# A change to a kernel

A Trainium2 kernel in raw Bass. Each change is traced through the code before it is run; then its result is given, and at the end why.

## The inputs

From the reference program:

~~~python
D_MODEL = 1024
BATCH = 1
SEQ = 512
DEPTH = 2
N_MIXERS = 3
HEAD_DIM = 64
DIFF_HEADS = D_MODEL // (2 * HEAD_DIM)
ATTN_QBLOCK = 128
DIL_HEADS = D_MODEL // HEAD_DIM
DIL_PATTERNS = ((128, 1), (512, 4), (2048, 16))
DIL_QBLOCK = 64
RWKV_HEADS = D_MODEL // HEAD_DIM
DECAY_LORA = 64
AAA_LORA = 64
GATE_LORA = 128
MEM_LEN = 256
XATT_HEADS = 4
D_FF = 2816
CONV_WIDTH = 3
ALPHA = (2 * DEPTH) ** 0.25
BETA = (8 * DEPTH) ** -0.25
LN_EPS = 1e-5
GN_EPS = 64e-5
NEG_INF = -1e30
N_A = len(range(0, DEPTH, N_MIXERS))
N_B = len(range(1, DEPTH, N_MIXERS))
N_C = len(range(2, DEPTH, N_MIXERS))
DEPTH_2 = 1
CHUNK = 64
GLA_HEADS = 4
GLA_DK = 64
GLA_DV = 128
GLA_GATE_RANK = 16
GLA_TAU = 16.0
ATT_HEADS = 8
ATT_DH = 64
IDX_HEADS = 8
IDX_DH = 32
TOPK_MAX = 256
Q_BLOCK = CHUNK
REL_BUCKETS = 32
REL_MAX_DIST = 128
N_GROUPS = 4
EXPERTS_PER_GROUP = 8
N_EXPERTS = N_GROUPS * EXPERTS_PER_GROUP
EXPERT_TOPK = 2
D_EXPERT = 128
EPS = 1e-6
GLA_QK_W = GLA_HEADS * GLA_DK
def setup_inputs(seed=0):
    out = dict(first_inputs(seed))
    for name, value in second_inputs(seed + 1).items():
        if name != "x":
            out[name + "_2"] = value
    return out
def setup_inputs(seed=0):
    import zlib
    import numpy as np
    out = dict(_drawn_inputs(seed))
    spreads = {}
    factors = {'diff_lambda': 5.7,
     'diff_subln': 3.174,
     'ffn_conv_b': 3.189,
     'g_gla_2': 10.674,
     'g_q_2': 8.0,
     'g_k_2': 8.0,
     'b_rg_2': 26.809,
     'b_re_2': 17.576,
     'rel_bias_2': 4.168,
     'g_ffn_2': 2.86}
    for name, (base, spread) in spreads.items():
        noise = np.random.default_rng([zlib.crc32(name.encode()), seed]).standard_normal(out[name].shape)
        drawn = base * np.exp(spread * noise) if base else spread * noise
        out[name] = jnp.asarray(drawn.astype(out[name].dtype))
    for name, factor in factors.items():
        out[name] = (out[name] * factor).astype(out[name].dtype)
    return out
~~~

## The kernel

This version passes the check below. Parts that the changes do not touch are left out, as marked.

~~~python
import math
from contextlib import ExitStack
import numpy as np
import concourse.bass as bass
from concourse import mybir
F32 = mybir.dt.float32
F32R = mybir.dt.float32r
I32 = mybir.dt.int32
ALU = mybir.AluOpType
ACT = mybir.ActivationFunctionType
AX_X = mybir.AxisListType.X
P = 128
T = 512
TT = T // P
# ... lines 15 to 19 left out
UC = 256
# ... lines 21 to 35 left out
DIFF_SLOPES = [2.0 ** -(h + 1) for h in range(DIFF_H)]
SLOPES = [2.0 ** (-8.0 * (h + 1) / DIL_H) for h in range(DIL_H)]
# ... lines 38 to 42 left out
class Lin:
    def __init__(self, base, step=0, reg=None):
        self.base, self.step, self.reg = base, step, reg
    def __add__(self, k):
        return Lin(self.base + k, self.step, self.reg)
    def __mul__(self, k):
        return Lin(self.base * k, self.step * k, self.reg)
    def half(self):
        assert self.step % 2 == 0
        return Lin(self.base // 2, self.step // 2, self.reg)
    @property
    def v(self):
        return self.base if self.reg is None or self.step == 0 else self.reg * self.step + self.base
    def at(self):
        return slice(self.base, self.base + 1) if self.reg is None or self.step == 0 else bass.ds(self.v, 1)
# ... lines 58 to 94 left out
def program(nc, a, out):
    with ExitStack() as ctx:
        base = (nc.sbuf_base + 31) // 32 * 32
        def at(name, kb, shape, dt=F32):
            return nc.alloc_sbuf_tensor_at(name, shape, dt, offset=base + int(kb * 1024))
# ... lines 100 to 102 left out
        xh = at("xh", 16, [P, KC, T], F32R)
        xl = at("xl", 32, [P, KC, T], F32R)
# ... lines 105 to 120 left out
        A0 = 146
# ... lines 122 to 145 left out
        x_k = at("x_k", A0 + 24, [P, KC, M])
        x_v = at("x_v", A0 + 32, [P, 2, D])
        x_q = at("x_q", 114, [P, KC, T])
        next_v = at("next_v", 110, [P, 2, 2, UC])
        x_pt = at("x_pt", A0 + 40, [P, 8, T])
        x_e = [at(f"x_e{n}", kb, [P, 4 * M]) for n, kb in enumerate((A0, A0 + 4, 106, 110))]
        f_c = at("f_c", A0, [P, 2, T])
        f_g = at("f_g", A0 + 4, [P, 2, T])
        f_y = at("f_y", A0 + 24, [P, 2, T])
        i_q = at("i_q", A0, [P, 2, T])
        i_k = at("i_k", A0 + 4, [P, T])
        i_mask_of = at("i_mask_of", A0 + 9, [P, TT * (TT + 1) // 2 * P])
        s_k = at("s_k", A0 + 14, [P, TT, T])
        s_q = at("s_q", A0 + 22, [P, TT, T])
        q_n4 = at("q_n4", A0 + 38, [P, 2, TT, T])
        s_v = at("s_v", A0 + 30, [P, TT, T])
# ... lines 162 to 168 stand in the diff
        walpha = at("walpha", 205, [P, UC])
        sm_t = at("sm_t", A0 + 14, [P, T])
        e_z = at("e_z", A0, [P, KC, T])
        e_tok = at("e_tok", A0 + 16, [P, TT, D])
        rt_t = at("rt_t", 110, [36, T])
        route = at("route", 112, [P, ROUTE])
        m_lg = at("m_lg", A0 + 48, [P, TT, 36])
        m_rb = at("m_rb", A0 + 48.75, [P, 36])
        m_tmp = at("m_tmp", A0 + 49, [P, TT, GROUPS, PER_GROUP])
        m_e = at("m_e", A0 + 49.5, [P, 5, TT, PER_GROUP])
        m_g = at("m_g", A0 + 50.25, [P, 16, TT])
        m_oh = at("m_oh", A0 + 50.5, [P, 3, TT, GROUPS])
        p_w = at("p_w", A0 + 50.75, [P, 192])
        p_row = at("p_row", A0 + 51.5, [P, TT], I32)
        p_group = at("p_group", A0 + 51.75, [P, 3], I32)
        e_cw = at("e_cw", A0 + 52, [P, TILES, PER_GROUP + 1])
# ... lines 185 to 213 left out
        i_r = at("i_r", 142, [P, 2, T])
        ps = ctx.enter_context(nc.psum_tensor("ps", [P, 8, T], F32))
# ... lines 216 to 243 left out
        U_QI, U_SM, U_QA, U_KA, U_VA, U_RA, U_QB, U_KB, U_VB, U_GA, U_GB, U_BR, U_OUT, U_RT = (
# ... lines 245 to 249 left out
        drained = [sem("drained0"), sem("drained1")]
# ... lines 251 to 270 left out
        sm_done, wi_tr, wi_s, i_qk, i_relu, i_acc, i_cut, i_mask, i_edge = (
            sem(n) for n in ("sm_done", "wi_tr", "wi_s", "i_qk", "i_relu", "i_acc", "i_cut",
# ... lines 273 to 286 left out
        e_hi, e_lo, e_done, e_xtr, e_xhi, e_xlo, e_silu, e_prod, e_htr, e_hhi, e_hlo = (
            sem("e_" + n) for n in ("hi", "lo", "done", "xtr", "xhi", "xlo", "silu", "prod", "htr", "hhi", "hlo"))
# ... lines 289 to 295 left out
        def dil_units(pg, j):
# ... lines 297 to 301 left out
            group = pg // 2 + 1
            if pg % 2 == 0:
                return [(Lin(U_ATT[1] + first), None, 0, group)]
            return [(Lin(U_ATT[1] + first + k), None, k + 1, group) for k in range(2)]
# ... lines 306 to 365 left out
        def emptied(eng, u):
            eng.wait_ge(drained[slot_of(u)], (u.half() * 2 + 2).v)
# ... lines 368 to 383 left out
        def _(sp):
# ... lines 385 to 454 left out
            def dil_load(u, pg, p, group):
                if group is None:
                    pair(u, lqkv, 3 * p * D + pg * P, (3 * p + 1) * D + pg * P)
                else:
                    square(u, lqkv, (3 * p + 2) * D + group * UC)
            for n, unit in enumerate(dil_first()):
                dil_load(*unit)
# ... lines 462 to 470 left out
            for pg, j in DIL_STEPS:
                for unit in dil_units(pg, j):
                    dil_load(*unit)
# ... lines 474 to 479 left out
            square(Lin(U_QA), w_in, C_QA)
# ... lines 481 to 484 left out
            square(Lin(U_KA), w_in, C_KA)
# ... lines 486 to 494 left out
            for n, (u, col) in enumerate(((U_QB, C_QB), (U_KB, C_KB), (U_VB, C_VB))):
# ... lines 496 to 525 left out
            def expert_weights(v, group):
                kind, g, half = EXPERT_UNITS[v]
                m, first = v % RAWS, group * PER_GROUP + g % PAIRS * 2
# ... lines 529 to 640 left out
        def _(act):
            def high(u, n=UC):
                s = slot_of(u)
                if u.step == 0 and u.base >= UNITS:
                    return
                act.wait_ge(raw_in[s], (u.half() * 32 + 32).v)
                if u.base >= 2:
                    act.wait_ge(chunk_done, (u * 2 + -2).v)
                act.activation(wh[:, s, 0:4, 0:n], raw[:, s, 0:4, 0:n], ACT.Copy).then_inc(hi_done, 1)
                act.activation(wh[:, s, 4:8, 0:n], raw[:, s, 4:8, 0:n], ACT.Copy).then_inc(hi_done, 1)
            def bank(j):
                return ps[:, j]
            def done(u, j):
                act.wait_ge(chunk_done, (u * 2 + (j + 1)).v)
            def copy_half(u, j, dst, func=ACT.Copy, scale=1.0):
                done(u, j)
                act.activation(dst(j), bank(j), func, scale=scale).then_inc(drained[slot_of(u)], 1)
            def copy_out(u, dst, func=ACT.Copy, scale=1.0):
                copy_half(u, 0, dst, func, scale)
                high(u + 2)
                copy_half(u, 1, dst, func, scale)
# ... lines 662 to 664 left out
            for c in range(KC):
                act.wait_ge(rows_landed[c // 2], 16)
                act.activation(xh[:, c], X[:, c], ACT.Copy).then_inc(xh_ready, 1)
                if c == 1:
                    high(Lin(0))
            high(Lin(1))
# ... lines 671 to 673 left out
            act.activation(subln8, par[:, 0, R_SUBLN:R_SUBLN + 1], ACT.Copy, scale=1 - LAMBDA_INIT)
# ... lines 675 to 680 left out
            def diff_store(u, role, j):
                g = u.base // 3
                copy_half(u, j, lambda j: (d_q, d_k)[role][:, g % 2, j],
                          scale=1.0 if role else 1 / DIFF_SLOPES[2 * g + j])
            def diff_exp(n):
# ... lines 686 to 689 left out
                for c in range(2):
                    act.activation((d_e, d_e1)[c][:, n % 3], d_t[:, b, c], ACT.Exp, bias=negm[:, b, c:c + 1],
                                   scale=0.125 * DIFF_SLOPES[h], accum_out=sums[:, b, c:c + 1]).then_inc(d_exp, 1)
# ... lines 693 to 699 left out
            def diff_head(h, stage):
# ... lines 701 to 708 left out
                elif stage == 1:
# ... lines 710 to 712 left out
                    act.activation(ps[:, 3], mean[:], ACT.Exp, scale=-0.5).then_inc(d_ln, 1)
                else:
                    act.wait_ge(d_on, h + 1)
                    act.activation(ps[:, 3], t2[:, 0], ACT.Copy, scale=subln8).then_inc(d_z, 1)
                    act.wait_ge(d_z, h + 1)
                    act.activation(ah[:, h], ps[:, 3], ACT.Copy).then_inc(ah_ready, 1)
            def diff_step(n):
                if n < DIFF_ITEMS:
                    diff_exp(n)
                    for u, role, q in diff_units(n):
                        if q == 1 and role < 2:
                            diff_store(u, role, 0)
                        if q == 3:
                            done(u, 1)
                            high(u + 2)
# ... lines 728 to 735 left out
            for u in range(3):
                if u < 2:
                    diff_store(Lin(u), u, 0)
                done(Lin(u), 1)
                high(Lin(u + 2))
# ... lines 741 to 747 left out
            def dil_project(u, pg, p, group):
                if group is None:
                    copy_half(u, 0, lambda j: l_q[:, pg % 2, p], scale=inv_slope[:, pg:pg + 1])
                    done(u, 1)
                    high(u + 2)
                    copy_half(u, 1, lambda j: l_k[:, pg % 2, p])
                else:
                    done(u, 1)
                    high(u + 2)
            def dil_exp(n, hd):
                m = n % 2
                act.wait_ge(l_negm, 2 * n + hd + 1)
                act.activation(l_e(n, hd), l_e(n, hd), ACT.Exp, bias=negm[:, hd, m:m + 1],
                               scale=0.125 * SLOPES[2 * (n // TT) + hd], accum_out=sums[:, hd, m:m + 1]
# ... lines 762 to 770 left out
            def dil_step(n, units):
# ... lines 772 to 785 left out
                for k, (u, pg, p, group) in enumerate(units):
                    if k == 0 and group is None:
                        copy_half(u, 0, lambda j: l_q[:, pg % 2, p], scale=inv_slope[:, pg:pg + 1])
                    if k == 0 and n >= 2:
                        dil_copy(n - 2, 2)
                    done(u, 1)
                    high(u + 2)
                    if group is None:
                        copy_half(u, 1, lambda j: l_k[:, pg % 2, p])
                if not units:
                    dil_copy(n - 2, 2)
            def next_values_high(half):
                def after(k):
                    u = Lin(U_NEXT_MV[2 * half + k])
                    done(u, 1)
                    high(u + 2)
                return after
            def norm(n, g_row, b_row=None, keep=False, memory=None, values=None):
# ... lines 804 to 818 left out
                act.activation(ps[:, RSTD], rstd[:], ACT.Exp, scale=-0.5).then_inc(ln_act, 1)
                for c in range(KC):
# ... lines 821 to 828 left out
                    if b_row is None:
                        act.activation(z, t2[:, c % 2], ACT.Copy, scale=par[:, 0, g_row + c:g_row + c + 1]
                                       ).then_inc(z_ready, 1)
                    else:
                        act.activation(by_class, as_u_j(t2[:, c % 2]), ACT.Identity,
                                       scale=par[:, 0, g_row + c:g_row + c + 1],
# ... lines 835 to 840 left out
                    else:
                        act.activation(xh[:, c], z, ACT.Copy).then_inc(xh_ready, 1)
# ... lines 843 to 847 left out
            def square_one(u, k, n, j):
                c = k * 2 + j
                act.wait_ge(drained[slot_of(u)], (u.half() * 2 + (j + 1)).v)
                act.wait_ge(acc_q_done, (c + KC * min(n, 6)).v)
                act.activation(t2[:, j:j + 1], X[:, c.at(), :], ACT.Square).then_inc(sq_done, 1)
            def residual(u0, n, early=None):
                def body(u, k):
                    square_one(u, k, n, 0)
                    done(u, 1)
                    high(u + 2)
# ... lines 858 to 863 left out
                done(Lin(u0 + 3), 1)
                high(Lin(u0 + 5))
            def skip(u, k):
                done(u, 1)
                high(u + 2)
# ... lines 869 to 873 left out
            def after_attention(layer):
                n0 = n = 3 * layer
                u0 = U_WO[layer]
                for k in range(2):
                    square_one(Lin(u0 + k), Lin(k), n, 0)
                    done(Lin(u0 + k), 1)
                    high(Lin(u0 + k + 2))
# ... lines 881 to 883 left out
                done(Lin(u0 + 2), 1)
                high(Lin(u0 + 4))
                square_one(Lin(u0 + 2), Lin(2), n, 1)
                squares(Lin(u0 + 3), Lin(3), n)
                done(Lin(u0 + 3), 1)
                high(Lin(u0 + 5))
                u0 = U_MEM[layer]
                def memory_unit(k):
                    u = Lin(u0 + k)
                    done(u, 0)
                    act.activation(x_k[:, 2 * k], bank(0)[:, 0:M], ACT.Copy).then_inc(drained[slot_of(u)], 1)
                    done(u, 1)
                    high(u + 2)
                    act.activation(x_k[:, 2 * k + 1], bank(1)[:, 0:M], ACT.Copy).then_inc(drained[slot_of(u)], 1)
                norm(n, R_LNG + 8 * n, R_LNB + 8 * n, memory=memory_unit)
                def queries(u, k):
                    for j in range(2):
                        done(u, j)
                        if j == 1:
                            high(u + 2)
                        act.activation(x_q[:, (k * 2 + j).at(), :], ps[:, j:j + 1],
                                       ACT.Copy).then_inc(drained[slot_of(u)], 1)
                over(act, U_MQ[layer], 4, queries)
                def cross_exp(i):
                    act.wait_ge(x_negm, TT * layer + i + 1)
                    for h in range(4):
                        at_ = 2048 + 1024 * (i % 2) + h * M
                        act.activation(x_e[i][:, h * M:(h + 1) * M], flat[:, at_:at_ + M], ACT.Exp,
                                       bias=negm[:, i % 2, h:h + 1], scale=1 / 16,
# ... lines 913 to 918 left out
                def values_out(k):
                    if layer == 0:
                        done(Lin(U_MV + k), 1)
                        high(Lin(U_MV + k + 2))
# ... lines 923 to 938 left out
                for part, width in enumerate(HIDDEN_PARTS):
                    def hidden(u, k):
# ... lines 941 to 943 left out
                        done(u, 0)
                        act.activation(f_c[:, b], bank(0), ACT.Identity, scale=w1, bias=bias).then_inc(f_cd, 1)
                        act.wait_ge(drained[s], (u.half() * 2 + 1).v)
                        act.activation(f_g[:, b], f_c[:, b], ACT.Gelu).then_inc(f_gd, 1)
                        done(u, 1)
                        high(u + 2)
                        act.wait_ge(drained[s], (u.half() * 2 + 2).v)
# ... lines 951 to 963 left out
            for unit in dil_first():
                dil_project(*unit)
            for n, (pg, j) in enumerate(DIL_STEPS):
                dil_step(n, dil_units(pg, j))
            for n in range(len(DIL_STEPS) - 2, len(DIL_STEPS)):
                for turn in range(3):
                    dil_copy(n, turn)
            dil_high(KC - 1)
            after_attention(1)
            norm(6, R_GMIX)
            def unit(u, dst, func=ACT.Copy, scale=1.0):
                copy_out(Lin(u), dst, func, scale)
            def pairs_of(x):
                return lambda j: x[:, 2 * j:2 * j + 2, :].rearrange("p t n -> p (t n)")
            unit(U_QI, lambda j: i_q[:, j])
            s = U_SM % 2
            done(Lin(U_SM), 0)
# ... lines 981 to 1000 stand in the diff
                    done(u, j)
                    if j == 1:
                        high(u + 2)
                    act.activation(g_v[:, 2 * j:2 * j + 2, k * UC:(k + 1) * UC],
                                   bank(j).rearrange("p (t n) -> p t n", t=2), ACT.Copy
                                   ).then_inc(drained[slot_of(u)], 1)
            for k in range(2):
                unit(U_RA + k, lambda j: g_r[:, 2 * k + j], ACT.Silu)
            exp_and_ln()
            for j in range(2):
                act.wait_ge(g_mm, j + 1)
                act.activation(pairs_of(g_d)(j), ps[:, 4 + j], ACT.Abs).then_inc(g_abs, 1)
            for j in range(2):
                act.wait_ge(g_abs, 1 + j)
                act.activation(pairs_of(g_d)(j), pairs_of(g_d)(j), ACT.Exp, scale=-1.0).then_inc(g_abs, 1)
            for j in range(2):
# ... lines 1017 to 1030 stand in the diff
                    act.wait_ge(g_ll, h - 1)
                act.activation(zz[:, h % 2], ps[:, 4 + h], ACT.Copy).then_inc(g_sq, 1)
                act.activation(t2[:, h % 2], ps[:, 4 + h], ACT.Square).then_inc(g_sq, 1)
            def gla_rstd(h):
                act.wait_ge(g_st_mm, h + 1)
                if h >= 1:
                    act.wait_ge(g_ln, 2 * h)
                act.activation(mean[:], ps[:, 4 + h], ACT.Ln, bias=eps_rms).then_inc(g_ln, 1)
                act.wait_ge(g_ln, 2 * h + 1)
                if h >= 1:
                    act.wait_ge(g_n, h)
                act.activation(rstd[:], mean[:], ACT.Exp, scale=-0.5).then_inc(g_ln, 1)
            def gla_high(h):
                act.wait_ge(g_y, h + 1)
                act.activation(gh[:, h], zz[:, h % 2], ACT.Copy).then_inc(g_hh, 1)
            gla_squares(0)
            gla_squares(1)
            act.wait_ge(g_o, TT)
# ... lines 1049 to 1057 stand in the diff
            def shared_values(k, j):
                u = Lin(U_VB + k)
                done(u, j)
# ... lines 1061 to 1077 stand in the diff
                shared_values(1, j)
            act.wait_ge(q_mm, 8)
            for n in (1, 0):
                act.activation(q_n4[:, n], ps[:, 4 - 4 * n:8 - 4 * n], ACT.Ln, bias=eps_rms).then_inc(q_ln, 1)
            for n in range(2):
                act.wait_ge(q_ln, 2 - n)
                act.activation(q_n4[:, n], q_n4[:, n], ACT.Exp, scale=-0.5).then_inc(q_ln, 1)
            def shared_exp(n, hd):
                w, m = P * (n % TT + 1), n % 2
                act.wait_ge(s_negm, 2 * n + hd + 1)
                act.activation(s_e(n, hd)[:, 0:w], s_e(n, hd)[:, 0:w], ACT.Exp, bias=negm[:, hd, m:m + 1], scale=0.125,
                               accum_out=sums[:, hd, m:m + 1]).then_inc(s_exp, 1)
            def shared_copy(n, hd):
                w = P * (n % TT + 1)
                act.wait_ge(s_tr, 2 * n + hd + 1)
                if n >= 1:
                    act.wait_ge(s_pv, n)
                act.activation(s_pt[:, hd, 0:w], ps[:, 6 + hd, 0:w], ACT.Copy).then_inc(s_ptr, 1)
            def gate_raw(u, k, j):
                done(u, j)
                if j == 1:
                    high(u + 2)
# ... lines 1100 to 1102 left out
                act.activation(dst, bank(j), ACT.Copy).then_inc(drained[slot_of(u)], 1)
            def gate(u, k, halves=range(2)):
                for j in halves:
                    done(u, j)
                    if j == 1:
                        high(u + 2, P if u.base + 2 >= U_BR else UC)
                    act.activation(gate_b[:, 2 * k + j], bank(j), ACT.Sigmoid).then_inc(drained[slot_of(u)], 1)
# ... lines 1110 to 1125 left out
            def gate_late(k):
                for j in range(2):
                    act.wait_ge(drained[(U_GA + k) % 2], (U_GA + k) // 2 * 2 + j + 1)
# ... lines 1129 to 1135 left out
            def branch(u, k, n=P):
                done(u, 1)
                high(u + 2, n)
                act.wait_ge(b_sum, (k + 1).v)
                act.activation(xh[:, k.at(), :], zz[:, k.base % 2:k.base % 2 + 1, :], ACT.Copy).then_inc(xh_ready, 1)
# ... lines 1141 to 1153 left out
            done(Lin(U_RT), 0)
# ... lines 1155 to 1200 left out
        def _(dve):
            def bank(j):
                return ps[:, j]
            def done(u, j):
                dve.wait_ge(chunk_done, (u * 2 + (j + 1)).v)
# ... lines 1206 to 1210 left out
            for c in range(KC):
                dve.wait_ge(xh_ready, c + 1)
                dve.tensor_tensor(xl[:, c], X[:, c], xh[:, c].bitcast(F32), ALU.subtract).then_inc(xl_ready, 1)
# ... lines 1214 to 1224 left out
            def diff_values(u, j):
                done(u, j)
                dve.tensor_copy(d_v[:, u.base // 3 % 2, 2 * j:2 * j + 2, :], bank(j).rearrange("p (t n) -> p t n", t=2)
                                ).then_inc(drained[slot_of(u)], 1)
# ... lines 1229 to 1275 left out
            def dil_values(u, p, group):
                for j in range(2):
                    done(u, j)
                    dve.tensor_copy(l_v[:, group % 2, p, 2 * j:2 * j + 2, :], bank(j).rearrange("p (t n) -> p t n", t=2)
                                    ).then_inc(drained[slot_of(u)], 1)
# ... lines 1281 to 1304 left out
            def dil_step(n, units):
# ... lines 1306 to 1312 left out
                for u, pg, p, group in units:
                    if group is not None:
                        dil_values(u, p, group)
# ... lines 1316 to 1319 left out
            def scale_input(c, r):
                x_hi, x_lo, out = xh[:, c.at(), :].bitcast(F32), xl[:, c.at(), :].bitcast(F32), X[:, c.at(), :]
# ... lines 1322 to 1327 left out
            def update(u, k, r=None, n=None):
# ... lines 1329 to 1332 left out
                for j in range(2):
# ... lines 1334 to 1337 left out
                    done(u, j)
                    if r == 3:
                        dve.tensor_tensor(by_class(xc), by_class(xc), classes(psum), ALU.add).then_inc(drained[s], 1)
                    else:
                        dve.tensor_tensor(xc, xc, psum, ALU.add).then_inc(drained[s], 1)
                    if n is not None and c.base < KC - 1:
                        last = c.base == KC - 2
                        if n < 6:
                            own(drained[s], u.half() * 2 + (j + 1))
# ... lines 1347 to 1356 left out
            def next_values_copy(half):
                def after(k):
# ... lines 1359 to 1361 left out
                    for j in range(2):
                        done(u, j)
                        dve.tensor_copy(next_v[:, j, k, :], bank(j)[:, 0:UC]).then_inc(drained[slot_of(u)], 1)
                return after
            def norm(n, rms=False, keep=False, values=None):
# ... lines 1367 to 1379 left out
                for c in range(KC + 1):
# ... lines 1381 to 1391 left out
                    if e >= 0 and not keep:
                        dve.wait_ge(xh_ready, KC * event + e + 1)
                        dve.tensor_tensor(xl[:, e], e_z[:, e] if n == 7 else ps[:, 2 + e % 2], xh[:, e].bitcast(F32),
                                          ALU.subtract).then_inc(xl_ready, 1)
            def after_attention(layer):
# ... lines 1397 to 1409 left out
                def cross_values(k):
# ... lines 1411 to 1413 left out
                    for j in range(2):
                        done(u, j)
                        dve.tensor_copy(x_v[:, j, k * UC:(k + 1) * UC], bank(j)[:, 0:UC]
                                        ).then_inc(drained[slot_of(u)], 1)
# ... lines 1418 to 1455 left out
                for part, width in enumerate(HIDDEN_PARTS):
                    def hidden(u, k):
# ... lines 1458 to 1462 left out
                        dve.scalar_tensor_tensor(out=f_c[:, b, 1:T], in0=bank(0)[:, 0:T - 1], scalar=w0,
                                                 in1=f_c[:, b, 1:T], op0=ALU.mult, op1=ALU.add).then_inc(f_left, 1)
                        own(f_left, F + 1)
                        dve.scalar_tensor_tensor(out=f_c[:, b, 0:T - 1], in0=bank(0)[:, 1:T], scalar=w2,
                                                 in1=f_c[:, b, 0:T - 1], op0=ALU.mult, op1=ALU.add
                                                 ).then_inc(drained[s], 1)
                        done(u, 1)
                        dve.wait_ge(f_gd, (F + 1).v)
                        dve.tensor_tensor(f_y[:, b], f_g[:, b], bank(1), ALU.mult).then_inc(drained[s], 1)
# ... lines 1472 to 1482 left out
            for u, pg, p, group in dil_first():
                if group is not None:
                    dil_values(u, p, group)
# ... lines 1486 to 1497 left out
            for m in range(8 * (TT - 1)):
                i, h = m // 8 + 1, m % 8
                w = P * (i + 1)
                dve.wait_ge(i_relu, m + 1)
                if h == 0:
                    dve.tensor_scalar(i_m(i, 0, w), i_r[:, m % 2, 0:w], wi_row[:, i, h:h + 1], None, ALU.mult
                                      ).then_inc(i_acc, 1)
                else:
                    own(i_acc, m)
                    dve.scalar_tensor_tensor(out=i_m(i, 0, w), in0=i_r[:, m % 2, 0:w], scalar=wi_row[:, i, h:h + 1],
                                             in1=i_m(i, 0, w), op0=ALU.mult, op1=ALU.add).then_inc(i_acc, 1)
                if h == 7:
                    own(i_acc, m + 1)
# ... lines 1511 to 1531 left out
            for j in range(2):
                dve.wait_ge(g_ex, j + 1)
                half = slice(2 * j, 2 * j + 2)
                dve.tensor_tensor(g_d[:, half, :], g_d[:, half, :], g_k[:, half, :], ALU.mult).then_inc(g_kd, 1)
# ... lines 1536 to 1547 left out
            def gla_scale(h):
# ... lines 1549 to 1552 left out
                dve.scalar_tensor_tensor(out=z, in0=z, scalar=par[:, 0, R_GGLA:R_GGLA + 1], in1=g_r[:, h],
# ... lines 1554 to 1562 left out
            for n in range(8):
                if n % 4 == 0:
                    dve.wait_ge(q_ln, 3 + n // 4)
                x, row = ((s_q, R_GQ), (s_k, R_GK))[n // 4]
# ... lines 1567 to 1596 left out
            def branch(u, k):
# ... lines 1598 to 1600 left out
                for j in range(2):
                    done(u, j)
                    dve.tensor_tensor(t2[:, j:j + 1], (gate_a, gate_b)[j][:, k.at(), :],
                                      ps[:, j:j + 1], ALU.mult).then_inc(drained[s], 1)
                own(drained[s], u.half() * 2 + 2)
                dve.tensor_tensor(zz[:, b], t2[:, 0], t2[:, 1], ALU.add).then_inc(b_sum, 1)
                dve.wait_ge(xh_ready, (k + (KC * MIXED + 1)).v)
                dve.tensor_tensor(xl[:, k.at(), :], zz[:, b:b + 1], xh[:, k.at(), :].bitcast(F32), ALU.subtract
# ... lines 1609 to 1621 left out
            done(Lin(U_RT), 1)
            dve.tensor_tensor(m_lg[:], bank(1)[:, 0:TT * 36].rearrange("p (t n) -> p t n", t=TT),
                              m_rb[:].unsqueeze(1).to_broadcast([P, TT, 36]), ALU.add).then_inc(drained[U_RT % 2], 1)
            own(drained[U_RT % 2], U_RT + 1)
            dve.sem_inc(drained[U_RT % 2], 1)
# ... lines 1627 to 1733 left out
            def sorted_low(tile, half):
                dve.wait_ge(e_xhi, 2 * tile + half + 1)
                c = slice(4 * half, 4 * half + 4)
# ... lines 1737 to 1751 left out
            def hidden_low(g):
                two = slice(g % PAIRS * 2, g % PAIRS * 2 + 2)
# ... lines 1754 to 1783 left out
        def _(pe):
            def begin(u):
                pe.wait_ge(lo_done, (u + 1).v)
                return slot_of(u)
            def free(u, j):
                if u.base >= 1:
                    before = u + -1
                    pe.wait_ge(drained[slot_of(before)], (before.half() * 2 + (j + 1)).v)
# ... lines 1792 to 1797 left out
            def columns(u, hi, lo, kcs=KC, width=T, ready=None, count=2):
                s = begin(u)
                def product(j, kc):
                    cols = slice(j * P, (j + 1) * P)
                    if kc == 0:
                        free(u, j)
                    mm = triple(ps[:, j, 0:width], wh[:, s, kc, cols], wl[:, s, kc, cols],
                                hi[:, kc], lo[:, kc], kc == 0, kc == kcs - 1)
                    if kc == kcs - 1:
                        mm.then_inc(chunk_done, 1)
                if ready:
                    for kc in range(kcs):
                        ready(kc)
                        for j in range(count):
                            product(j, kc)
                else:
                    for j in range(count):
                        for kc in range(kcs):
                            product(j, kc)
            def rows(u, hi, lo, tiles=TT, bank=0):
                s = begin(u)
                for t in range(tiles):
                    rows_of(u, s, t, hi, lo, TT // tiles, bank)
            def rows_of(u, s, t, hi, lo, halves=1, bank=0):
                j, side = (t // 2, t % 2) if halves == 1 else (t, 0)
                last = side == 2 - halves
                if side == 0 and bank == 0:
                    free(u, j)
                for kc in range(KC):
                    mm = triple(ps[:, bank + j, side * UC:(side + 1) * UC],
                                hi[:, kc, t * P:(t + 1) * P], lo[:, kc, t * P:(t + 1) * P], wh[:, s, kc], wl[:, s, kc],
                                kc == 0, kc == KC - 1)
                if last:
                    mm.then_inc(chunk_done, 1)
            def quarter(u, group, q):
                s = slot_of(u)
                if q == 0:
                    begin(u)
                if group is not None:
                    rows_of(u, s, q, xh, xl)
                    return
                j = q // 2
                cols = slice(j * P, (j + 1) * P)
                if q % 2 == 0:
                    free(u, j)
                for kc in range(4 * (q % 2), 4 * (q % 2) + 4):
                    mm = triple(ps[:, j], wh[:, s, kc, cols], wl[:, s, kc, cols], xh[:, kc], xl[:, kc],
                                kc == 0, kc == KC - 1)
                if q % 2:
                    mm.then_inc(chunk_done, 1)
            def split_ready(event):
                return lambda kc: pe.wait_ge(xl_ready, KC * event + kc + 1)
            def diff_scores(n):
# ... lines 1851 to 1856 left out
                for c in range(2):
                    half = slice(64 * c, 64 * c + 64)
# ... lines 1859 to 1883 left out
            def diff_step(n):
                if n < DIFF_ITEMS:
                    diff_scores(n)
                    for u, role, q in diff_units(n):
                        quarter(u, 0 if role == 2 else None, q)
# ... lines 1889 to 1893 left out
            def differential(ready):
                columns(Lin(0), xh, xl, ready=ready)
                columns(Lin(1), xh, xl)
                rows(Lin(2), xh, xl)
# ... lines 1898 to 1904 left out
            def dil_scores(n):
                j, par_ = n % TT, n // TT % 2
                cols = slice(j * P, (j + 1) * P)
                if n >= 1:
                    pe.wait_ge(l_scored, 4 * n)
                for hd in range(2):
                    part = slice(64 * hd, 64 * hd + 64)
                    pe.matmul(ps[:, 4 + hd], l_q[part, par_, 0, cols], l_k[part, par_, 0, :], start=True, stop=True)
                for p in (1, 2):
                    for hd in range(2):
                        part = slice(64 * hd, 64 * hd + 64)
# ... lines 1916 to 1933 left out
            def dil_mix(n):
                pg, j = n // TT, n % TT
                group = pg // 2 % 2
# ... lines 1937 to 1939 left out
                for k in range(6):
                    for hd in range(2):
                        cols = slice(64 * (2 * (pg % 2) + hd), 64 * (2 * (pg % 2) + hd) + 64)
                        value = l_v[:, group, 0, k, cols] if k < TT else l_v[:, group, k - 3, j, cols]
# ... lines 1944 to 1948 left out
            def dil_step(n, units):
                dil_scores(n)
                for q in range(TT):
                    if units:
                        u, _, _, group = units[0]
                        quarter(u, group, q)
                    if n >= 2 and q < 3:
                        dil_flip(n - 2, q)
                for u, _, _, group in units[1:]:
                    for q in range(TT):
                        quarter(u, group, q)
                if n >= 2:
                    dil_mix(n - 2)
            def dilated(ready):
                for unit, (u, _, _, group) in enumerate(dil_first()):
                    if group is None:
                        columns(u, xh, xl, ready=ready if unit == 0 else None)
                    else:
                        rows(u, xh, xl)
# ... lines 1968 to 1975 left out
            def stats(n):
# ... lines 1977 to 1981 left out
                pe.wait_ge(drained[last % 2], last // 2 * 2 + 2)
# ... lines 1983 to 1985 left out
            def next_value_rows(half):
                for k in range(2):
                    rows(Lin(U_NEXT_MV[2 * half + k]), mh, ml, tiles=2)
            def after_attention(layer):
# ... lines 1990 to 1992 left out
                columns(Lin(u0), ah, al, ready=lambda kc: pe.wait_ge(got, kc + 1))
                columns(Lin(u0 + 1), ah, al)
                columns(Lin(u0 + 2), ah, al)
                columns(Lin(u0 + 3), ah, al)
                pe.wait_ge(ml_done, 4 * (layer + 1))
                stats(n0)
                for k in range(4):
                    columns(Lin(U_MEM[layer] + k), mh, ml, width=M)
                first = split_ready(n0 + 1)
                over(pe, U_MQ[layer], 4, lambda u, k: columns(u, xh, xl, ready=first if k.base == 0 else None))
# ... lines 2003 to 2018 left out
                def values(k):
                    if layer == 0:
                        rows(Lin(U_MV + k), mh, ml, tiles=2)
# ... lines 2022 to 2049 left out
                over(pe, U_MO[layer], 4, lambda u, k: columns(
# ... lines 2051 to 2055 left out
                for part, width in enumerate(HIDDEN_PARTS):
                    first = split_ready(n0 + 2) if part == 0 else None
                    over(pe, u0, width, lambda u, k: columns(u, xh, xl, ready=first if k.base == 0 else None))
                    over(pe, u0 + width, 4, lambda u, k: columns(
# ... lines 2060 to 2068 left out
            after_attention(1)
            def square_stats():
                pe.wait_ge(acc_q_done, KC * 6 + KC)
                pe.matmul(ps[:, SQUARE], mean_d, acc_q[:], start=True, stop=False)
                pe.wait_ge(sq_done, KC * 7 + KC)
                pe.matmul(ps[:, SQUARE], mean_d, t2[:, 1], start=False, stop=True).then_inc(stat_mm, 1)
            for c in range(KC):
                pe.wait_ge(sq_done, KC * 6 + c + 1)
                pe.matmul(ps[:, 5], mean_d, zz[:, c % 2], start=c == 0, stop=c == KC - 1
                          ).then_inc(keep_mm, 1)
            columns(Lin(U_QI), xh, xl, ready=split_ready(6))
            columns(Lin(U_SM), xh, xl, count=1)
            pe.wait_ge(sm_done, 1)
            free(Lin(U_SM), 1)
            pe.matmul(ps[:, 1], rep32[0:32, :], sm_t[0:32, :], start=True, stop=True
                      ).then_inc(chunk_done, 1)
# ... lines 2085 to 2100 stand in the diff
                columns(Lin(U_RA + k), xh, xl)
            pe.wait_ge(i_relu, 8 * (TT - 1))
            pe.wait_ge(wa_in, 48)
            for t in range(TT):
                mm = pe.matmul(ps[:, 4 + t // 2, (t % 2) * UC:(t % 2 + 1) * UC], sm_t[64:81, t * P:(t + 1) * P],
                               walpha[64:81, :], start=True, stop=True)
# ... lines 2107 to 2112 stand in the diff
                               start=True, stop=True)
                if t % 2:
                    mm.then_inc(g_mm, 1)
            for b in range(2):
                for p in range(2):
                    for ch in range(TT):
                        part = slice(64 * b, 64 * b + 64)
# ... lines 2120 to 2126 stand in the diff
                for h in (2 * p, 2 * p + 1):
                    for c in range(8):
                        part = slice(64 * (c % 2), 64 * (c % 2) + 64)
                        mm = pe.matmul(ps[64 * (h % 2):64 * (h % 2) + 64, 4 + 2 * p + c % 2, c // 2 * P:(c // 2 + 1) * P],
# ... lines 2131 to 2137 stand in the diff
                for c in range(8):
                    mm = pe.matmul(ps[:, 4 + h, 64 * c:64 * (c + 1)], g_st[part, h // 2, c, :],
                                   g_q[part, h // 2, 64 * c:64 * (c + 1)], start=True, stop=True)
                mm.then_inc(g_o, 1)
# ... lines 2142 to 2154 stand in the diff
                if n == 4:
                    emptied(pe, Lin(U_VB))
                    emptied(pe, Lin(U_VB + 1))
                pe.matmul(ps[:, (n + 4) % 8], half_mean, q_n4[:, n // 4, n % 4], start=True, stop=True
                          ).then_inc(q_mm, 1)
            def shared_scores(n):
                p, i = n // TT, n % TT
                if i == 0:
                    pe.wait_ge(q_n, 5 + p)
                if n >= 1:
                    pe.wait_ge(s_scored, 2 * n)
                for hd in range(2):
                    part = slice(64 * hd, 64 * hd + 64)
                    pe.matmul(ps[:, 4 + hd, 0:P * (i + 1)], s_q[part, p, i * P:(i + 1) * P], s_k[part, p, 0:P * (i + 1)],
                              start=True, stop=True).then_inc(s_qk, 1)
            def shared_flip(n, hd):
# ... lines 2171 to 2189 left out
            columns(Lin(U_GA), xh, xl)
            for n in range(SHARED_STEPS + 2):
# ... lines 2192 to 2196 left out
                if n < SHARED_STEPS:
                    quarter(Lin(U_GA + 1 + n // 4), None, n % 4)
                else:
                    for q in range(2):
                        quarter(Lin(U_GB + 1), None, 2 * (n - SHARED_STEPS) + q)
                if n >= 2:
                    shared_mix(n - 2)
            for k in range(2, 4):
                columns(Lin(U_GB + k), xh, xl)
            pe.wait_ge(s_ll, TT)
            pe.wait_ge(g_ll, TT)
            def branch(u, k):
                s = begin(u)
# ... lines 2210 to 2218 left out
            over(pe, U_OUT, 4, lambda u, k: columns(u, xh, xl, ready=first if k.base == 0 else None))
            square_stats()
            columns(Lin(U_RT), xh, xl, ready=split_ready(8), count=1)
# ... lines 2222 to 2281 left out
            def down(v, g):
# ... lines 2283 to 2287 left out
                for part in range(2):
                    for e in range(2):
                        cols = slice(e * D + part * T, e * D + (part + 1) * T)
# ... lines 2291 to 2327 left out
def by_chunk(rows):
    return np.ascontiguousarray(rows.reshape(rows.shape[0], KC, P).transpose(2, 1, 0))
def parameters(inputs):
    par = np.zeros((P, 3, P), np.float32)
    for row, name in ((R_LNG, "ln_g"), (R_LNB, "ln_b"), (R_GMIX, "g_mix_2"), (R_GFFN, "g_ffn_2"),
                      (R_SUBLN, "diff_subln"), (R_GGLA, "g_gla_2")):
        rows = inputs[name].reshape(-1, P)
        par[:, 0, row:row + rows.shape[0]] = rows.T
# ... lines 2336 to 2358 left out
~~~

## The check

Each version is built for the chip and then run in the instruction-level simulator with its race detector on. The run must end, and the outputs must be finite and agree with the reference within bounds. A version can fail by a data race, a semaphore race, a deadlock, NaN or inf, wrong values, a read of memory that it has not written, or a refusal by the build. The simulator fills memory that was never written with NaN and refuses most reads of bytes that still belong to an earlier tile.

## Change 1, to the kernel above

~~~diff
--- before.py
+++ after.py
@@ -162,7 +162,7 @@
         g_q = at("g_q", A0 + 38, [P, 2, T])
         g_k = at("g_k", A0 + 42, [P, TT, UC])
         g_v = at("g_v", A0 + 46, [P, TT, T])
-        g_r = at("g_r", A0 + 30, [P, TT, T])
+        g_r = at("g_r", A0, [P, TT, T])
         g_a = at("g_a", 138, [P, TT, UC])
         g_d = at("g_d", 200, [P, TT, UC])
         g_dec = at("g_dec", 204, [P, 2, 8])
@@ -981,20 +981,30 @@
             act.activation(sm_t[0:80, :], ps[0:80, 0, :], ACT.Copy).then_inc(sm_done, 1)
             done(Lin(U_SM), 1)
             high(Lin(U_SM + 2))
-            act.activation(i_k[:], ps[:, 1], ACT.Copy).then_inc(drained[s], 1)
-            act.sem_inc(drained[s], 1)
+            act.activation(i_k[:], ps[:, 1], ACT.Copy).then_inc(drained[s], 2)
             act.wait_ge(wi_tr, 1)
             act.activation(wi_row, ps[:, 4, 0:32].rearrange("p (t n) -> p t n", t=TT), ACT.Copy, scale=1 / 16
                            ).then_inc(wi_s, 1)
-            for m in range(8 * (TT - 1)):
-                i = m // 8 + 1
-                act.wait_ge(i_qk, m + 1)
-                if m >= 2:
-                    act.wait_ge(i_acc, m - 1)
-                act.activation(i_r[:, m % 2, 0:P * (i + 1)], ps[:, 4 + m % 4, 0:P * (i + 1)], ACT.Relu
-                               ).then_inc(i_relu, 1)
-            unit(U_QA, lambda j: g_q[:, j], scale=1 / 8)
-            unit(U_KA, pairs_of(g_k))
+            def index_relus(group):
+                for m in range(4 * group, 4 * group + 4):
+                    i = m // 8 + 1
+                    act.wait_ge(i_qk, m + 1)
+                    if m >= 2:
+                        act.wait_ge(i_acc, m - 1)
+                    act.activation(i_r[:, m % 2, 0:P * (i + 1)], ps[:, 4 + m % 4, 0:P * (i + 1)], ACT.Relu
+                                   ).then_inc(i_relu, 1)
+            index_relus(0)
+            index_relus(1)
+            copy_half(Lin(U_QA), 0, lambda j: g_q[:, j], scale=1 / 8)
+            index_relus(2)
+            high(Lin(U_QA + 2))
+            copy_half(Lin(U_QA), 1, lambda j: g_q[:, j], scale=1 / 8)
+            index_relus(3)
+            index_relus(4)
+            copy_half(Lin(U_KA), 0, pairs_of(g_k))
+            index_relus(5)
+            high(Lin(U_KA + 2))
+            copy_half(Lin(U_KA), 1, pairs_of(g_k))
             for k in range(2):
                 u = Lin(U_VA + k)
                 for j in range(2):
@@ -1017,14 +1027,15 @@
                 act.wait_ge(g_abs, 3 + j)
                 act.activation(pairs_of(g_d)(j), pairs_of(g_d)(j), ACT.Ln, bias=ones[:, 0:1]).then_inc(g_abs, 1)
             unit(U_QB, lambda j: s_q[:, j])
+            unit(U_QB + 1, lambda j: s_q[:, 2 + j])
             for j in range(2):
                 act.wait_ge(g_mm, j + 3)
                 act.activation(pairs_of(g_d)(j), ps[:, 6 + j], ACT.Exp).then_inc(g_ex, 1)
             act.wait_ge(g_mm, 5)
             for j in range(2):
                 act.activation(g_dec[:, j], ps[:, 4 + j, 0:8], ACT.Exp, scale=1 / 16).then_inc(g_ex, 1)
-            unit(U_QB + 1, lambda j: s_q[:, 2 + j])
             unit(U_KB, lambda j: s_k[:, j])
+            unit(U_KB + 1, lambda j: s_k[:, 2 + j])
             def gla_squares(h):
                 act.wait_ge(g_o, h + 1)
                 if h >= 2:
@@ -1049,9 +1060,6 @@
             for s in range(2):
                 act.wait_ge(drained[s], (U_QB + s) // 2 * 2 + 2)
             act.activation(q_n4[:, 0], s_q[:], ACT.Square).then_inc(q_sq, 1)
-            unit(U_KB + 1, lambda j: s_k[:, 2 + j])
-            gla_rstd(0)
-            gla_rstd(1)
             for s in range(2):
                 act.wait_ge(drained[s], (U_KB + s) // 2 * 2 + 2)
             act.activation(q_n4[:, 1], s_k[:], ACT.Square).then_inc(q_sq, 1)
@@ -1061,17 +1069,19 @@
                 act.activation(s_v[:, 2 * j:2 * j + 2, k * UC:(k + 1) * UC],
                                bank(2 * k + j).rearrange("p (t n) -> p t n", t=2), ACT.Copy
                                ).then_inc(drained[slot_of(u)], 1)
+            gla_rstd(0)
+            gla_rstd(1)
+            done(Lin(U_VB), 1)
+            high(Lin(U_VB + 2))
             for h in range(2):
                 gla_high(h)
                 gla_squares(h + 2)
-            done(Lin(U_VB), 1)
-            high(Lin(U_VB + 2))
+            for j in range(2):
+                shared_values(0, j)
             gla_rstd(2)
             gla_rstd(3)
             gla_high(2)
             gla_high(3)
-            for j in range(2):
-                shared_values(0, j)
             done(Lin(U_VB + 1), 1)
             high(Lin(U_VB + 3))
             for j in range(2):
@@ -2085,16 +2095,24 @@
             for t in range(TT):
                 tr = pe.transpose(ps[:, 4, t * 8:(t + 1) * 8], sm_t[32:40, t * P:(t + 1) * P], ident[32:40, 32:40])
             tr.then_inc(wi_tr, 1)
+            def index_scores(group):
+                for m in range(4 * group, 4 * group + 4):
+                    i, h = m // 8 + 1, m % 8
+                    rows_ = slice(32 * (h % 4), 32 * (h % 4) + 32)
+                    if m >= 4:
+                        pe.wait_ge(i_relu, m - 3)
+                    pe.matmul(ps[:, 4 + m % 4, 0:P * (i + 1)], i_q[rows_, h // 4, i * P:(i + 1) * P],
+                              i_k[rows_, 0:P * (i + 1)], start=True, stop=True).then_inc(i_qk, 1)
+            quarter(Lin(U_QA), None, 0)
             pe.wait_ge(wi_s, 1)
-            for m in range(8 * (TT - 1)):
-                i, h = m // 8 + 1, m % 8
-                rows_ = slice(32 * (h % 4), 32 * (h % 4) + 32)
-                if m >= 4:
-                    pe.wait_ge(i_relu, m - 3)
-                pe.matmul(ps[:, 4 + m % 4, 0:P * (i + 1)], i_q[rows_, h // 4, i * P:(i + 1) * P],
-                          i_k[rows_, 0:P * (i + 1)], start=True, stop=True).then_inc(i_qk, 1)
-            columns(Lin(U_QA), xh, xl)
-            rows(Lin(U_KA), xh, xl)
+            index_scores(0)
+            for q in range(1, TT):
+                quarter(Lin(U_QA), None, q)
+                index_scores(q)
+            for q in range(TT):
+                quarter(Lin(U_KA), 0, q)
+                if q < 2:
+                    index_scores(4 + q)
             for k in range(2):
                 rows(Lin(U_VA + k), xh, xl)
             for k in range(2):
@@ -2107,6 +2125,7 @@
                 if t % 2:
                     mm.then_inc(g_mm, 1)
             columns(Lin(U_QB), xh, xl)
+            columns(Lin(U_QB + 1), xh, xl)
             for t in range(TT):
                 pe.wait_ge(g_la, t // 2 + 1)
                 mm = pe.matmul(ps[:, 6 + t // 2, (t % 2) * UC:(t % 2 + 1) * UC], later, g_a[:, t, :],
@@ -2120,7 +2139,7 @@
                         mm = pe.matmul(ps[:, 4 + b, p * 4 + ch:p * 4 + ch + 1], g_a[part, ch, p * P:(p + 1) * P],
                                        ones[part, 0:1], start=True, stop=True)
             mm.then_inc(g_mm, 1)
-            columns(Lin(U_QB + 1), xh, xl)
+            columns(Lin(U_KB), xh, xl)
             pe.wait_ge(g_kd, 2)
             pe.wait_ge(g_ex, 4)
             for p in range(2):
@@ -2131,7 +2150,7 @@
                                        g_d[part, c // 2, 64 * h:64 * h + 64], g_v[part, c // 2, P * h:P * (h + 1)],
                                        start=True, stop=True)
                 mm.then_inc(g_mm, 1)
-            columns(Lin(U_KB), xh, xl)
+            columns(Lin(U_KB + 1), xh, xl)
             pe.wait_ge(g_state, 16)
             for h in range(TT):
                 part = slice(64 * (h % 2), 64 * (h % 2) + 64)
@@ -2142,13 +2161,15 @@
             def gla_stats(h):
                 pe.wait_ge(g_sq, 2 * h + 2)
                 pe.matmul(ps[:, 4 + h], mean_p, t2[:, h % 2], start=True, stop=True).then_inc(g_st_mm, 1)
-            columns(Lin(U_KB + 1), xh, xl)
+            rows(Lin(U_VB), xh, xl)
             gla_stats(0)
             gla_stats(1)
-            rows(Lin(U_VB), xh, xl)
-            gla_stats(2)
-            gla_stats(3)
-            rows(Lin(U_VB + 1), xh, xl, bank=2)
+            s = begin(Lin(U_VB + 1))
+            for t in range(TT):
+                if t == 3:
+                    gla_stats(2)
+                    gla_stats(3)
+                rows_of(Lin(U_VB + 1), s, t, xh, xl, bank=2)
             pe.wait_ge(q_sq, 2)
             pe.wait_ge(g_ln, 2 * TT)
             for n in range(8):
~~~

### Trace

1. The hunks.
- `g_r` moves from A0+30 to A0 (8 KiB).
- ACT: the `i_k` copy increments `drained[s]` by 2 at once. The 24 relus become six groups interleaved with the `U_QA` and `U_KA` copies.
- ACT: `U_QB+1` moves before the `g_ex` work, and `U_KB+1` moves before `gla_squares`.
- ACT: `gla_rstd(0..1)` follow the `s_k` square. `shared_values(0, j)` precede `gla_rstd(2)`.
- PE: index scores (banks 4 to 7) interleave with quarters of `U_QA` and `U_KA` (banks 0, 1).
- PE: `U_QB+1`, `U_KB`, `U_KB+1` and `U_VB` each move one place earlier. `gla_stats(2..3)` fall between t=2 and t=3 of `U_VB+1` (banks 2, 3).

2. `g_r` bytes. It is 4·512·4 = 8192 B, so A0..A0+8. Printed tenants there are `i_q` (A0..A0+4) and `i_k` (A0+4..A0+6); `i_mask_of` starts at A0+9. Can the Silu copy of `U_RA` overwrite `i_q` while a score still reads it? ACT has waited `i_qk` up to 24 in `index_relus(5)`, and every score increments `i_qk` on its own matmul, so all reads are over. Reader: `gla_scale` on DVE with `in1=g_r[:, h]`. The later `e_z` at A0 comes after the router norm. The hole A0+6..A0+9 and the place of `s_e` are in omitted lines, so a further tenant cannot be excluded there.

3. `s_v` at A0+30..A0+38 was the old `g_r` home. `shared_values(0, j)` now writes `s_v` before heads 2 and 3 are scaled. With the old address this would destroy `g_r`; with the new one no printed buffer live at that time overlaps. The move is what makes the reordering sound.

4. The `drained[s]` increment by 2. PE waits are `free(U_QA, 0)` at count +1 and `free(U_QA, 1)` at +2, both met together, after the `i_k` copy has read bank 1. Bank 0 was read by the `sm_t` copy, earlier on ACT's strict FIFO, and PE also waits `sm_done`. Formerly the bare `sem_inc` could fire before the copy completed; now nothing can. Is an increment of 2 legal on an activation? The Trainium skill's summary says compute semaphores increment by 1, as against 16 for DMA, but describes no refusal of 2. A residual risk of refusal stays.

5. First trips of the index interleave. PE: `quarter(U_QA, None, 0)` accumulates kc 0..3 in bank 0, then waits `wi_s`. `wi_s` follows ACT's `i_k` copy, which needs `done(U_SM, 1)`, already issued by the rep32 matmul, and stands behind `high(U_SM + 2)`. No cycle. Score m=0 writes bank 4 after `wi_s`, so the transposes there have been read. Scores m=0..3 need no `i_relu`. Quarter 1 continues bank 0 with kc 4..7; the scores' `start=True` touches only banks 4 to 7, so its written bits survive.

6. Middle trips.
- `index_scores(1)`, m=4..7, needs `i_relu` 1..4: given by `index_relus(0)`. ACT then runs `index_relus(1)`.
- `copy_half(U_QA, 0)` needs quarter 1, already before scores(1).
- Quarter 2 needs `drained` of `U_SM` at +2: met. Scores(2) need `i_relu` 5..8: met; `index_relus(2)` gives 12.
- `high(U_QA + 2)` waits `chunk_done` 2·U_QA+2, that is quarter 3, which PE issues after scores(2) without another ACT event. Met.
- Scores(3) need 9..12: met.

7. Last trips. `quarter(U_KA, 0, 0)` begins with `lo_done` for `U_KA`, whose high half is `high(U_SM + 2)`, ahead of all relus, and `free` at `drained` of `U_QA` +1, given by its first copy. Scores(4) need 13..16, from `index_relus(3)`, which ACT runs before either copy of `U_KA`. `index_relus(4)` gives 20. Quarter 1 ends bank 0 of `U_KA`, `copy_half(U_KA, 0)` follows, scores(5) need 17..20, `index_relus(5)` finishes at 24. Quarters 2 and 3 need `drained` of `U_QA` +2, given before relus(3). No cycle. The omitted producer of `lo_done` and the load of `U_QA+2` could only matter if they waited on late index counts; no printed line shows that.

8. DVE in that stretch: ACT waits `i_acc` m-1, which DVE gives on `i_relu` m-1 (printed loop). Relu m writes `i_r[:, m % 2]`, last read at accumulation m-2, covered by count m-1. The PSUM bank 4+m%4 is reused at m after `i_relu` m-3, the relu of m-4. Both guards are retained. `g_q` at A0+38 and `g_k` at A0+42 miss `i_r` (142), `i_q`, `i_k` and `i_mask_of`.

9. `U_QB+1` and `U_KB`. PE issues QB, QB+1, then the `later` matmuls with `g_la`. ACT runs both units after the `g_abs` work and before waiting `g_mm` 3, so the order matches. `high` runs QB+2, QB+3, then KB+2, KB+3, still ascending. `s_q` rows 2, 3 at A0+26..A0+30 meet no printed live buffer. `s_k` at A0+14 overlays `sm_t`, last read by the `walpha` matmuls; ACT has passed `g_mm` 5 from later matmuls, so those reads are done.

10. State part. After KB, PE waits `g_kd` 2 and `g_ex` 4, then writes banks 4 to 7. `g_ex` 4 is given by `g_dec` exps that stand before `unit(U_KB)` on ACT. KB+1 follows the state matmuls on PE; ACT's `unit(U_KB + 1)` precedes `gla_squares(0)`, which needs `g_o`, later on PE. Consistent.

11. The `q_n4` squares. Half 0 covers A0+38..A0+46 (`g_q`, `g_k`) and half 1 covers A0+46..A0+54 (`g_v`). Could the second, now ahead of `gla_rstd(0)`, hit a live `g_v`? ACT has `act.wait_ge(g_o, TT)`, whose matmuls follow every state matmul. The `drained` waits of KB cover `s_k` fully, since KB+1 was copied earlier.

12. GLA tail. PE: rows VB needs `drained` of KB+1, given. Then `gla_stats(0)`, `(1)` need `g_sq` 4, given. ACT: `gla_rstd(0)`, `(1)` (the second waits `g_n` 1 from DVE), `done(U_VB, 1)` met, `gla_high(0)`, `gla_squares(2)` after `g_ll` 1. PE at t=3 of `U_VB+1` waits `g_sq` 6 and 8: ACT reaches them without needing VB+1. `gla_rstd(2)` waits `g_st_mm` 3, given before t=3; `done(U_VB + 1, 1)` comes after it. No cycle. Stats use banks 6, 7 while VB+1 uses 2, 3, and t=2 is already a closed group.

13. The next step waits `q_sq` 2, `g_ln` 8, and `emptied` for both VB units before banks 0 to 3 are rewritten. `shared_values(0, j)` on ACT reads banks 0, 1 earlier; its increments meet `emptied`.

14. Weighing. No printed line gives a fault. The riskiest new access is `g_r` over `i_q`/`i_k`, closed by the `i_qk` wait in `index_relus(5)` ahead of the `U_RA` copies. The remaining doubt lies in unseen buffers near A0+6 and unseen SP waits. A pass is expected.

Verdict before the run: it passes the check (chance of passing: 77 in 100).

### Result

The version passed the check. It also gave the right result on a Trainium2 chip.

## Why change 1 passed

A near version read memory that it had not written, or went out of bounds:

~~~text
RuntimeError: Attempt to read data for sbuf tensor g_r_113 (id: 70) accessed memory that's potentially conflicting with
  - s_v_109 (line 99, 
~~~

From that version to this one:

~~~diff
--- before.py
+++ after.py
@@ -163,5 +163,5 @@
         g_k = at("g_k", A0 + 42, [P, TT, UC])
         g_v = at("g_v", A0 + 46, [P, TT, T])
-        g_r = at("g_r", A0 + 30, [P, TT, T])
+        g_r = at("g_r", A0, [P, TT, T])
         g_a = at("g_a", 138, [P, TT, UC])
         g_d = at("g_d", 200, [P, TT, UC])
~~~

The easiest place to break is `s_v`. In the changed ACT stream `shared_values(0, j)` runs before `gla_rstd(2)` and `gla_rstd(3)`. It writes columns 0 to 255 of all four `s_v` rows, at A0+30 to A0+38. `gla_scale` on DVE still needs `in1=g_r[:, h]` for heads 2 and 3, since their rstd comes later in the ACT program. In the kernel before the change, both names held those same 8 KiB safely: `shared_values(0, j)` came after `gla_high(3)`, whose `act.wait_ge(g_y, h + 1)` waits for `g_y` 4.

`g_r = at("g_r", A0, [P, TT, T])` keeps the new order right. `g_r` takes A0 to A0+8, clear of `s_v`. The nearest printed former tenants are `i_q` and `i_k`; `index_relus(5)` waits `i_qk` to 24, so all score reads end before the `U_RA` copies.

The near version differs only in that address, A0+30. Its message names a read of `g_r` conflicting with `s_v`. The message names no instruction; from the code the reader is likely `gla_scale` on head 2, the first head whose rows `shared_values(0, j)` can overwrite before they are read. The deciding rule, from the code and the message, is that bytes may get a new tenant only after the old tenant's last read.

The trace in hindsight. The forecast was right, and step 3 decided it: the old address "would destroy `g_r`", which the near version's message bears out. Step 14 instead ranked `g_r` over `i_q`/`i_k` as riskiest, a place that also closes.

Step 2 is false in "The later `e_z` at A0 comes after the router norm": DVE reads `e_z[:, e] if n == 7` inside that norm, which feeds `U_RT` through `split_ready(8)`. It is harmless, since PE waits `g_ll` to TT before `branch`. Step 2's list of printed tenants is also incomplete: `x_e[0]`, `x_e[1]`, `f_c` and `f_g` lie in A0 to A0+8 too. They are also harmless, since they belong to `after_attention`, which stands before `U_QI` in the program.

The pass settles the doubts of steps 2 and 4 for build and simulator: no unseen tenant near A0+6 conflicted, and the increment of 2 was accepted. The chip run also gave the right result. Steps 2 and 7 left omitted lines open; step 12 takes DVE's `g_ll` and `g_n` increments from omitted lines.

To carry over. When a copy into a buffer is moved ahead of work that still reads another buffer at the same offset, compare both byte ranges and find the wait after the old tenant's last read, or a new address that separates them.
